# A change to a kernel

A Trainium2 kernel in Tile. Each change is traced through the code before it is run; then its result is given, and at the end why.

## The inputs

From the reference program:

~~~python
D_MODEL = 1024
BATCH = 1
SEQ = 512
DEPTH = 1
N_META = 16
BLOCK = 128
META_PAD = BLOCK - N_META
RET_HEADS = 4
RET_DK = D_MODEL // 8
RET_DV = D_MODEL // 4
DIFF_HEADS = 8
DIFF_HD = D_MODEL // 16
DIFF_VD = 2 * DIFF_HD
CONV_WIDTH = D_MODEL
CONV_K = 3
N_BRANCH = 3
BRANCH_W = D_MODEL
D_FF = 4 * D_MODEL
EPS = 1e-6
NEG_INF = -1e30
IN_WIDTHS = (RET_HEADS * RET_DK, RET_HEADS * RET_DK, RET_HEADS * RET_DV, RET_HEADS * RET_DV,
             2 * DIFF_HEADS * DIFF_HD, 2 * DIFF_HEADS * DIFF_HD, DIFF_HEADS * DIFF_VD,
             CONV_WIDTH, CONV_WIDTH, CONV_WIDTH, N_BRANCH * D_MODEL)
D_IN = sum(IN_WIDTHS)
CHUNK = 64
Q_BLOCK = 128
SB_HEADS = 8
SB_HEAD_DIM = 64
GLA_HEADS = 4
GLA_HEAD_DK = 128
GLA_HEAD_DV = 256
GATE_RANK = 16
GATE_TAU = 16.0
D_FF_2 = 2816
CONV_W = 3
N_BRANCHES = 2
SB_WIDTH = SB_HEADS * SB_HEAD_DIM
GLA_K_WIDTH = GLA_HEADS * GLA_HEAD_DK
GLA_V_WIDTH = GLA_HEADS * GLA_HEAD_DV
_drawn_inputs = setup_inputs
def setup_inputs(seed=0):
    out = dict(first_inputs(seed))
    for name, value in second_inputs(seed + 1).items():
        if name != "x":
            out[name + "_2"] = value
    return out
def setup_inputs(seed=0):
    import zlib
    import numpy as np
    out = dict(_drawn_inputs(seed))
    spreads = {}
    factors = {'diff_subln_w': 4.377,
     'gla_head_norm_2': 5.211,
     'norm_mix_post_2': 3.504,
     'norm_ffn_pre_2': 3.202,
     'conv_b_2': 5.115,
     'norm_ffn_post_2': 4.911}
    for name, (base, spread) in spreads.items():
        noise = np.random.default_rng([zlib.crc32(name.encode()), seed]).standard_normal(out[name].shape)
        drawn = base * np.exp(spread * noise) if base else spread * noise
        out[name] = __import__('jax').numpy.asarray(drawn.astype(out[name].dtype))
    for name, factor in factors.items():
        out[name] = (out[name] * factor).astype(out[name].dtype)
    return out
~~~

## The kernel

This version passes the check below. Parts that the changes do not touch are left out, as marked.

~~~python
import math
from collections import deque
from contextlib import ExitStack
import numpy as np
import concourse.bass as bass
import concourse.tile as tile
from concourse import mybir
from concourse._compat import with_exitstack
F32 = mybir.dt.float32
F32R = mybir.dt.float32r
U32 = mybir.dt.uint32
AF = mybir.ActivationFunctionType
ALU = mybir.AluOpType
P = 128
DM = 1024
SEQ = 512
META = 16
LT = META + SEQ
EPS = 1e-6
NCH = DM // P
DFF2 = 2816
NF2 = DFF2 // P
LAM_INIT = 0.8 - 0.6 * math.exp(0.0)
DIFF_HD = 64
_VECS = [("norm1", 8), ("norm2", 8), ("final", 8), ("conv", 24), ("subln", 1),
# ... lines 26 to 31 left out
NV = _o
_SLABS = [("rq", 2), ("rk", 2), ("rv", 4), ("rg", 4), ("dq", 4), ("dk", 4), ("dv", 4),
# ... lines 34 to 42 left out
NSLAB = _o
LW = 7 * 64 + P
_CONSTS = [("ident", P), ("ret", 4 * LT), ("dist", LT), ("tri", P),
# ... lines 46 to 50 left out
NC_ = _o
# ... lines 52 to 54 left out
XR = [(META, SEQ)]
NBIG = 16
NSTK = 6
NATT = 7
NROW = 6
NBLK = 5
JO = [0, 512, 896, 1152]
@with_exitstack
def hybrid_then_sb_gla_kernel(ctx, tc, xT, meta2T, vecs, lamv, consts, wlr, wgk, slabs, yT):
    nc = tc.nc
    V, S, G = nc.vector, nc.scalar, nc.gpsimd
    class InOrder:
        def matmul(self, *a, **k):
            return tc.keep_in_program_order(nc.tensor.matmul(*a, **k))
        def transpose(self, *a, **k):
            return tc.keep_in_program_order(nc.tensor.transpose(*a, **k))
    T = InOrder()
    PSUM = bass.MemoryType.PSUM
    cp = ctx.enter_context(tc.tile_pool(name="cp", bufs=1))
    wp = ctx.enter_context(tc.tile_pool(name="wp", bufs=2))
    bigp = ctx.enter_context(tc.tile_pool(name="bigp", bufs=1))
    sp = ctx.enter_context(tc.tile_pool(name="sp", bufs=2))
    pmm = ctx.enter_context(tc.tile_pool(name="pmm", bufs=2, space=PSUM))
    plg = ctx.enter_context(tc.tile_pool(name="plg", bufs=2, space=PSUM))
    pms = ctx.enter_context(tc.tile_pool(name="pms", bufs=2, space=PSUM))
    dramp = ctx.enter_context(tc.tile_pool(name="dramp", bufs=1, space=bass.MemoryType.DRAM))
    n_ = [0]
    def nm(s):
        n_[0] += 1
        return f"{s}_{n_[0]}"
    def big(dt=F32):
        return bigp.tile([P, 2, LT], dt, tag="big", name=nm("big"), bufs=NBIG)
    def stk(dt=F32):
        return bigp.tile([P, 2, LT], dt, tag="stk", name=nm("stk"), bufs=NSTK)
    def att(dt=F32):
        return bigp.tile([P, 2, LT], dt, tag="att", name=nm("att"), bufs=NATT)
    def flat(t, n):
        return t.rearrange("p a n -> p (a n)")[:, :n]
    def flat2(t):
        return [t[:, :LT], t[:, LT:2 * LT]]
    def row(name, n=LT, dt=F32):
        return sp.tile([P, LT], dt, tag="row", name=nm(name), bufs=NROW)[:, :n]
    def blk(name, dt=F32):
        return sp.tile([P, 1376], dt, tag="blk", name=nm(name), bufs=NBLK)
    def small(shape, tag, bufs=2):
        return sp.tile(shape, F32, tag=tag, name=nm(tag), bufs=bufs)
    def mm():
        return pmm.tile([P, 512], F32, tag="mm", name=nm("mm"))
    def lg():
        return plg.tile([P, 2, 512], F32, tag="lg", name=nm("lg"))
    def ms():
        return pms.tile([P, 512], F32, tag="ms", name=nm("ms"))
    wide, halves = [False], deque()
    def bank():
        if not wide[0]:
            return mm()
        if not halves:
            halves.extend((mm(), ms()))
        return halves.popleft()
    def widen(on):
        wide[0] = on
        halves.clear()
    def mul(eng, out, a, b):
        eng.tensor_tensor(out=out, in0=a, in1=b, op=ALU.mult)
    def add(eng, out, a, b):
        eng.tensor_tensor(out=out, in0=a, in1=b, op=ALU.add)
    def two(ap):
        return ap.rearrange("p (a n) -> p a n", a=2)
    S.preload_act_table_set("natural_log_exp_and_others")
    class Act:
        def __init__(self, n=4):
            self.hi = [big(F32R) for _ in range(n)]
            self.lo = [big(F32R) for _ in range(n)]
        def __call__(self, kc):
            return self.hi[kc // 2][:, kc % 2, :], self.lo[kc // 2][:, kc % 2, :]
    def split(t, hi, lo):
        S.copy(hi, t)
        V.tensor_tensor(out=lo, in0=t, in1=hi.bitcast(F32), op=ALU.subtract)
    def split_w(t, w, hi, lo):
        S.activation(hi, t, AF.Copy, scale=w)
        V.scalar_tensor_tensor(lo, t, w, hi.bitcast(F32), op0=ALU.mult, op1=ALU.subtract)
    def load(src, kc, cols):
        n = kc * cols
        raw = wp.tile([P, 1024], F32, tag="raw", name=nm("raw"), bufs=2)
        hi = wp.tile([P, 1024], F32R, tag="whi", name=nm("whi"), bufs=3)
        lo = wp.tile([P, 1024], F32R, tag="wlo", name=nm("wlo"), bufs=3)
        nc.sync.dma_start(raw[:, :n], src)
        S.copy(hi[:, :n], raw[:, :n])
        V.tensor_tensor(out=lo[:, :n], in0=raw[:, :n], in1=hi[:, :n].bitcast(F32), op=ALU.subtract)
        return (hi[:, :n].rearrange("p (k c) -> p k c", k=kc), lo[:, :n].rearrange("p (k c) -> p k c", k=kc))
    def piece(name, i, kc=8, cols=P):
        return load(slabs[2 * SOFF[name] + i, :, :kc * cols], kc, cols)
# ... lines 147 to 160 left out
    def late(ws, act, ranges):
        todo = [(w, bank(), s, n) for w in ws for s, n in ranges]
        kcn = ws[0][0].shape[1]
        for kcs in (range(kcn - 1), (kcn - 1,)):
            for (wh, wl), p, s, n in todo:
                for kc in kcs:
                    ah, al = act(kc)
                    T.matmul(p[:, :n], wh[:, kc, :], ah[:, s:s + n], start=kc == 0, stop=False)
                    T.matmul(p[:, :n], wh[:, kc, :], al[:, s:s + n], start=False, stop=False)
                    T.matmul(p[:, :n], wl[:, kc, :], ah[:, s:s + n], start=False, stop=kc == kcn - 1)
        return [p[:, :n] for _, p, s, n in todo]
    def prods(name, first, act, s, n, kc=8):
        yield from late([piece(name, first, kc=kc), piece(name, first + 1, kc=kc)], act, [(s, n)])
        for c in range(2, NCH):
            yield prod(piece(name, first + c, kc=kc), act, s, n)
    def run(parts):
        while True:
            try:
                next(parts)
            except StopIteration as e:
                return e.value
    def prod(w, act, s, n, j=0):
        return run(prod_parts(w, act, s, n, j))
    work = deque()
    def fill(n):
        while n > 0 and work:
            try:
                next(work[0])
                n -= 1
            except StopIteration:
                work.popleft()
    def share(n, i, k):
        fill(n * (i + 1) // k - n * i // k)
    def projT(w, act, ranges, j=0):
        for s, n in ranges:
            yield prod(w, act, s, n, j), s, n
    def rsqrt(out, ms_):
        S.activation(out, ms_, AF.Ln, bias=epsc)
        S.activation(out, out, AF.Exp, scale=-0.5)
    def sigmoid(out, t):
        S.activation(out, t, AF.Exp, scale=-1.0)
        S.activation(out, out, AF.Ln, bias=1.0)
        S.activation(out, out, AF.Exp, scale=-1.0)
    class Ssq:
        def __init__(self, n):
            self.acc, self.n, self.first = row("ssq"), n, True
        def add(self, t, scale=1.0, eng=None):
            if self.first:
                S.activation(self.acc[:, :self.n], t, AF.Square, scale=scale)
                self.first = False
            else:
                sq = row("sq", self.n)
                S.activation(sq, t, AF.Square, scale=scale)
                add(eng or V, self.acc[:, :self.n], self.acc[:, :self.n], sq)
        def mean(self, s, n):
            ps = ms()
            T.matmul(ps[:, :n], ones_dm, self.acc[:, s:s + n], start=True, stop=True)
            return ps[:, :n]
    def pr(t, c):
        return t[c // 2][:, c % 2, :]
    def xs(t, c):
        return t[c // 2][:, c % 2, META:]
    def rtile(name):
        return cp.tile([P, LT], F32, tag="rstd", name=name, bufs=2)
    xin = [att() for _ in range(4)]
    vec = cp.tile([P, NV], F32, tag="vec", name="vec")
    nc.sync.dma_start(vec, vecs)
    first = []
    for k in range(2):
        first.append([wp.tile([P, 1024], dt, tag=tag, name=nm(tag), bufs=bufs)
                      for dt, tag, bufs in ((F32, "raw", 2), (F32R, "whi", 3), (F32R, "wlo", 3))])
    def load_x(c):
        nc.sync.dma_start(pr(xin, c), xT[:, c, :])
        split_w(pr(xin, c), vcol("norm1", c), *h1(c))
    def load_half(k, half):
        raw, hi, lo = (t[:, 512 * half:512 * half + 512] for t in first[k])
        nc.sync.dma_start(raw, slabs[2 * SOFF["cc"] + k, :, 512 * half:512 * half + 512])
        split(raw, hi, lo)
    def vcol(name, i=0):
        o = VOFF[name] + i
        return vec[:, o:o + 1]
    ones_dm = cp.tile([P, P], F32, tag="ones_dm", name="ones_dm")
    G.memset(ones_dm, 1.0 / DM)
    ones_eps = cp.tile([P, P], F32, tag="ones_eps", name="ones_eps")
    G.memset(ones_eps, EPS / DM)
    eps2c = cp.tile([P, 1], F32, tag="eps2c", name="eps2c")
    G.memset(eps2c, EPS * EPS)
    ones_vd = cp.tile([P, P], F32, tag="ones_vd", name="ones_vd")
    G.memset(ones_vd, 1.0 / P)
    epsc = cp.tile([P, 1], F32, tag="epsc", name="epsc")
# ... lines 251 to 270 left out
    def stats1():
        psq = lg()
        for a in range(2):
            T.matmul(psq[:, a, :264], ones_dm, sq1.acc[:, 264 * a:264 * a + 264], start=True, stop=True)
        rsqrt(two(R1), psq[:, :, :264])
        mul(V, R1s, R1, R1)
    def const(name, tag=None):
        o, w = COFF[name]
        t = cp.tile([P, w], F32, tag="c_" + (tag or name), name="c_" + name)
        nc.sync.dma_start(t, consts[:, o:o + w])
        return t
    convA = Act()
    widen(True)
    for j in range(4):
# ... lines 285 to 302 left out
        for k in range(2):
# ... lines 304 to 306 left out
            if j == 0:
                if k == 0:
                    stats1()
                mul(V, u[:, W0:], u[:, W0:], R1s[:, W0:])
            V.tensor_scalar_mul(y, u[:, 14:14 + SEQ], vcol("conv", c))
            V.scalar_tensor_tensor(y, u[:, 15:15 + SEQ], vcol("conv", 8 + c), y, op0=ALU.mult, op1=ALU.add)
            V.scalar_tensor_tensor(y, u[:, 16:16 + SEQ], vcol("conv", 16 + c), y, op0=ALU.mult, op1=ALU.add)
            mul(G, y, y, R1[:, META:])
        for k in range(2):
# ... lines 316 to 333 left out
    neglam = cp.tile([P, 1], F32, tag="neglam", name="neglam")
    lv4 = lv.rearrange("p (a d) -> p a d", a=4)
    mul(V, lprod, lv4[:, 0::2, :], lv4[:, 1::2, :])
    V.reduce_sum(lsum, lprod, axis=mybir.AxisListType.X)
    S.activation(lsum, lsum, AF.Exp)
    V.tensor_scalar(neglam, lsum[:, 1:2], lsum[:, 0:1], -LAM_INIT, op0=ALU.subtract, op1=ALU.add)
    subw = cp.tile([P, 1], F32, tag="subw", name="subw")
    S.mul(subw, vcol("subln"), 1.0 - LAM_INIT)
    dacc = [dramp.tile([P, LT], F32, tag=f"dacc{i}", name=f"dacc{i}") for i in range(NCH)]
    dgate = [dramp.tile([P, LT], F32, tag=f"dgate{i}", name=f"dgate{i}") for i in range(2 * NCH)]
    def q_stack(t, s0):
        qA = stk(F32R)
        for m in range(2):
            own, other = slice(64 * m, 64 * m + 64), slice(64 - 64 * m, 128 - 64 * m)
            S.copy(qA[own, m, s0:], t[own, s0:])
            V.tensor_tensor(out=qA[other, m, s0:], in0=t[own, s0:], in1=qA[own, m, s0:].bitcast(F32), op=ALU.subtract)
        return qA
    def k_stack(t):
        kH, kL = stk(F32R), row("klo", LT, F32R)
        for m in range(2):
            own, other = slice(64 * m, 64 * m + 64), slice(64 - 64 * m, 128 - 64 * m)
            S.copy(kH[own, m, :], t[own])
            V.tensor_tensor(out=kL[own], in0=t[own], in1=kH[own, m, :].bitcast(F32), op=ALU.subtract)
            S.copy(kH[other, m, :], t[own])
        return kH, kL
    def qk_parts(out, name, c, act, R, ranges, scale=None):
        w = piece(name, c)
        for s, n in ranges:
            ps = yield from prod_parts(w, act, s, n)
            if scale is None:
                mul(V, out[:, s:s + n], ps, R[:, s:s + n])
            else:
                V.scalar_tensor_tensor(out[:, s:s + n], ps, scale, R[:, s:s + n], op0=ALU.mult, op1=ALU.mult)
            yield
    def branch_parts(c, bname, act, dst):
        a = row("a", SEQ)
        ps = yield from prod_parts(piece(bname, c), act, META, SEQ)
        S.copy(a, ps)
        nc.sync.dma_start(dst[:, META:], a)
        yield
# ... lines 374 to 391 left out
    def gates_beside(n):
        work.extend(gate_parts(*gates.popleft()) for _ in range(n))
    def meta_stack(rows, t, low):
        S.copy(rows[:META], t)
        S.copy(rows[96 - low:96 - low + META], t)
        V.tensor_tensor(out=rows[low:low + META], in0=t, in1=rows[:META].bitcast(F32), op=ALU.subtract)
# ... lines 398 to 446 left out
    def ret_values(h, b):
# ... lines 448 to 461 left out
        rsqrt(rs, mv[:, 1:2])
        V.tensor_scalar(hd["out"][:, b, :], po, mv[:, 0:1], rs, op0=ALU.subtract, op1=ALU.mult)
    def ret_out_parts(h):
        rn = rets.pop(h)["out"]
# ... lines 466 to 481 left out
    def diff_parts(c):
# ... lines 483 to 489 left out
        vm = hd["vm"] = sp.tile([P, P], F32R, tag="qp", name=nm("vm"), bufs=3)
# ... lines 491 to 499 left out
        pt = ms()
        T.transpose(pt[:META, :P], tv[:, :META], ident)
        G.memset(vm.bitcast(F32), 0.0)
        meta_stack(vm, pt[:META, :P], 32)
        yield from parts
        hd["kH"], hd["kL"] = k_stack(t)
        heads[c] = hd
    def diff_logits(c, qb, m, st):
        hd = heads[c]
        if qb == 0 and m == 0:
            hd["tab"], hd["mt"] = row("dtab"), small([P, 4, META], "mt")
            S.mul(hd["tab"], dist, 2.0 ** (2 - c))
        nk = META + P * (qb + 1)
        q0 = META + P * qb
        if m == 0:
            st["p"], st["sm"] = att(), small([P, 4], "sm", 4)
        t, sm = st["p"][:, m, :], st["sm"]
        rows = slice(64 * m, 64 * m + 64)
        lt = lg()
        if nk <= 512:
            parts = [(lt[:, 0, :nk], 0, nk)]
            src, dst, dt = lt[:, 0, :nk], t[:, :nk], hd["tab"][:, 384 - P * qb:]
        else:
            parts = [(lt[:, 0, :264], 0, 264), (lt[:, 1, :264], 264, 264)]
            src, dst, dt = lt[:, :, :264], two(t), two(hd["tab"])
        for o, k0, kn in parts:
            T.matmul(o, hd["q"][:, m, q0:q0 + P], hd["kH"][:, m, k0:k0 + kn], start=True, stop=False)
            T.matmul(o, hd["q"][rows, m, q0:q0 + P], hd["kL"][rows, k0:k0 + kn], start=False, stop=True)
        V.tensor_tensor_reduce(dst, src, dt, scale=-0.125, scalar=3.0e38, op0=ALU.add, op1=ALU.min,
                               accum_out=sm[:, m:m + 1])
        S.activation(t[:, :nk], t[:, :nk], AF.Exp, bias=sm[:, m:m + 1], scale=-1.0, accum_out=sm[:, 2 + m:3 + m])
        if m == 1:
            t0 = st["p"][:, 0, :]
            V.reciprocal(sm[:, 2:4], sm[:, 2:4])
            mul(V, sm[:, 3:4], sm[:, 3:4], neglam)
            V.tensor_scalar_mul(t[:, :nk], t[:, :nk], sm[:, 3:4])
            V.scalar_tensor_tensor(t0[:, :nk], t0[:, :nk], sm[:, 2:3], t[:, :nk], op0=ALU.mult, op1=ALU.add)
            G.tensor_copy(hd["mt"][:, qb, :], t0[:, :META])
    def diff_transpose(c, qb, st):
        hd, prob = heads[c], st["p"][:, 0, :]
        if qb == 0:
            hd["aT"] = [blk("aT", F32R), blk("aT", F32R)]
        pt = ms()
        for j in range(qb + 1):
            T.transpose(pt[:, P * j:P * (j + 1)], prob[:, META + P * j:META + P * (j + 1)], ident)
        for j in range(0, qb + 1, 2):
            n = min(2, qb + 1 - j)
            o, step = JO[j] + P * (qb - j), 384 if j == 0 else P
            hi, lo = (t[:, o:o + 2 * step].rearrange("p (j q) -> p j q", j=2)[:, :n, :P] for t in hd["aT"])
            split(pt[:, P * j:P * (j + n)].rearrange("p (j q) -> p j q", j=n), hi, lo)
    def diff_meta(c):
        hd = heads[c]
        pt = ms()
        for qb in range(4):
            T.transpose(pt[:META, P * qb:P * (qb + 1)], hd["mt"][:, qb, :], ident)
        am = att(F32R)[:, 0, :SEQ]
        G.memset(am[:96].bitcast(F32), 0.0)
        meta_stack(am, pt[:META, :], 64)
        hd["am"] = am
    def diff_values(c):
        hd = heads[c]
        pa = hd["pa"] = ms()
        T.matmul(pa, hd["vm"][:96], hd["am"][:96], start=True, stop=False)
        for j in range(4):
            w, o = slice(JO[j], JO[j] + SEQ - P * j), pa[:, P * j:]
            T.matmul(o, hd["v"][:, 0, j], hd["aT"][0][:, w], start=False, stop=False)
            T.matmul(o, hd["v"][:, 0, j], hd["aT"][1][:, w], start=False, stop=False)
            T.matmul(o, hd["v"][:, 1, j], hd["aT"][0][:, w], start=False, stop=j == 3)
        fin = hd["fin"] = att()
        S.activation(fin[:, 0, :SEQ], pa, AF.Square)
    def diff_norm(c):
        hd = heads.pop(c)
        pa, sq, y = hd["pa"], hd["fin"][:, 0, :SEQ], hd["fin"][:, 1, :SEQ]
        pn = ms()
        T.matmul(pn, ones_vd, sq, start=True, stop=True)
        rsqrt(sq, pn)
        V.scalar_tensor_tensor(y, pa, subw, sq, op0=ALU.mult, op1=ALU.mult)
        hi, lo = diffA(c)
        split(y, hi[:, META:], lo[:, META:])
    run(ret_parts(0))
    for h in range(4):
        if h < 3:
            work.append(ret_parts(h + 1))
        if h == 0:
            work.extend(branch_parts(c, "wb2", convA, dacc[c]) for c in range(NCH))
        else:
            work.append(ret_out_parts(h - 1))
            gates_beside((0, 2, 2, 4)[h])
        if h == 3:
            work.append(diff_parts(0))
        n = (24, 16, 16, 18)[h]
        todo = [(ret_weights, 0), (ret_weights, 1)] + [(ret_values, b) for b in range(4)]
        for i, (f, x) in enumerate(todo):
            f(h, x)
            share(n, i, len(todo))
        fill(100)
    work.append(ret_out_parts(3))
    fill(1)
    ahead = {}
    for m in range(2):
        diff_logits(0, 0, m, ahead)
        fill(1)
    for c in range(NCH):
        n = 0
        if c + 1 < NCH:
            work.append(diff_parts(c + 1))
            n += 6
        if c == 0:
            work.extend(branch_parts(i, "wb0", retA, dgate[NCH + i]) for i in range(NCH))
            n += 17
        else:
            gates_beside(2 if c < 7 else 4)
            n += 4 if c < 7 else 8
        for qb in range(4):
            cur, ahead = ahead, {}
            nxt = (c, qb + 1) if qb < 3 else (c + 1, 0)
            while nxt[0] < NCH and nxt[0] not in heads:
                fill(1)
            if nxt[0] < NCH:
                diff_logits(*nxt, 0, ahead)
            share(n - 3 * (c == 7), 2 * qb, 8)
            if nxt[0] < NCH:
                diff_logits(*nxt, 1, ahead)
            if qb == 0 and c > 0:
                diff_values(c - 1)
            diff_transpose(c, qb, cur)
            share(n - 3 * (c == 7), 2 * qb + 1, 8)
            if qb == 0 and c > 0:
                diff_norm(c - 1)
        fill(100 if c + 1 < NCH else 1)
        diff_meta(c)
    fill(1)
    diff_values(NCH - 1)
    fill(1)
    diff_norm(NCH - 1)
    fill(100)
    widen(True)
    mA = Act()
    pss = prods("wb1", 0, diffA, META, SEQ)
    for c in range(NCH):
        g, a = row("g", SEQ), row("a", SEQ)
        nc.sync.dma_start(g, dgate[c][:, META:])
        nc.sync.dma_start(a, dacc[c][:, META:])
        mul(V, g, g, next(pss))
        add(V, g, g, a)
        hi, lo = mA(c)
        split(g, hi[:, META:], lo[:, META:])
    x2 = [stk() for _ in range(4)]
    for c in range(NCH):
        nc.sync.dma_start(xs(x2, c), xT[:, c, META:])
    h2 = Act()
    sq2 = Ssq(SEQ)
    for c, ps in enumerate(prods("wo1", 0, mA, META, SEQ)):
        a = xs(x2, c)
        add(V, a, a, ps)
        hi, lo = h2(c)
        split_w(a, vcol("norm2", c), hi[:, META:], lo[:, META:])
        sq2.add(a)
    Rf = rtile("Rf")[:, :SEQ]
    wfm = cp.tile([P, NCH], F32, tag="wfm", name="wfm")
    mul(V, wfm, vec[:, VOFF["final"]:VOFF["final"] + NCH], vec[:, VOFF["mixpre"]:VOFF["mixpre"] + NCH])
    meta2 = row("meta2", NCH * META).rearrange("p (c n) -> p c n", c=NCH)
    for sl in range(4):
        uA = Act()
        for f in range(8):
            (ps, s, n), = projT(piece("up1", 8 * sl + f), h2, XR)
            if sl == 0 and f == 0:
                rsqrt(Rf, sq2.mean(0, SEQ))
            r = row("r", SEQ)
            S.activation(r, ps, AF.Relu)
            mul(V, r, r, Rf)
            S.activation(r, r, AF.Square)
            hi, lo = uA(f)
            split(r, hi[:, META:], lo[:, META:])
        if sl == 3:
            hn = Act()
            nc.sync.dma_start(meta2, meta2T)
            sqx, sqf = Ssq(SEQ), Ssq(LT)
        for c, ps in enumerate(prods("dn1", 8 * sl, uA, META, SEQ)):
            a = xs(x2, c)
            add(V, a, a, ps)
            if sl == 3:
                hi, lo = hn(c)
                split_w(a, wfm[:, c:c + 1], hi[:, META:], lo[:, META:])
                split_w(meta2[:, c, :], vcol("mixpre", c), hi[:, :META], lo[:, :META])
                sqx.add(a)
                if c == 0:
                    S.activation(sqf.acc[:, META:], a, AF.Square, scale=vcol("final", c))
                    S.activation(sqf.acc[:, :META], meta2[:, c, :], AF.Square)
                else:
                    sq = row("sq")
                    S.activation(sq[:, META:], a, AF.Square, scale=vcol("final", c))
                    S.activation(sq[:, :META], meta2[:, c, :], AF.Square)
                    add(V, sqf.acc, sqf.acc, sq)
    keep = [dramp.tile([P, SEQ], F32, tag=f"keep{i}", name=f"keep{i}") for i in range(16)]
    def final_norm():
        r1 = row("r1", SEQ)
        rsqrt(r1, sqx.mean(0, SEQ))
        for c in range(NCH):
            a = xs(x2, c)
            V.scalar_tensor_tensor(a, a, vcol("final", c), r1, op0=ALU.mult, op1=ALU.mult)
            nc.sync.dma_start(keep[c], a)
    def cload(dst, name, w):
        o, _ = COFF[name]
        nc.sync.dma_start(dst, consts[:, o:o + w])
    KB = [(P * i, P) for i in range(4)] + [(SEQ, META)]
    R2 = rtile("R2")
    def stats2():
        fm = lg()
        for a in range(2):
            T.matmul(fm[:, a, :264], ones_dm, sqf.acc[:, 264 * a:264 * a + 264], start=True, stop=False)
            f = META if a == 0 else 0
            T.matmul(fm[:, a, f:264], ones_eps, sqx.acc[:, 264 * a + f - META:264 * a + 264 - META], start=False, stop=True)
        S.activation(R2[:, :META], fm[:, 0, :META], AF.Ln, bias=epsc)
        S.activation(R2[:, META:264], fm[:, 0, META:264], AF.Ln, bias=eps2c)
        S.activation(R2[:, 264:], fm[:, 1, :264], AF.Ln, bias=eps2c)
        S.activation(R2, R2, AF.Exp, scale=-0.5)
    lrw = load(wlr, 8, P)
    lr = row("lr")
    G.memset(lr, 1.0)
    for ps, (s, n) in zip(late([lrw], hn, H528), H528):
        S.copy(lr[:16, s:s + n], ps[:16, :])
    stats2()
    mul(V, lr[:16], lr[:16], R2[:16])
    wgks = row("wgk", 512)
    nc.sync.dma_start(wgks[:17, :], wgk)
    final_norm()
    mall_t, lmask_t = stk(F32R), stk()
    lmask = flat(lmask_t, LW)
    cload(lmask, "lmask", LW)
    tmp = flat(att(), 8 * P)
    cload(tmp, "mall", 8 * P)
    S.copy(flat(mall_t, 8 * P), tmp)
    mall = flat(mall_t, 8 * P).rearrange("p (l t) -> p l t", l=8)
    tri = cp.tile([P, P], F32R, tag="tri", name="tri")
    tmp = row("tri", P)
    cload(tmp, "tri", P)
    S.copy(tri, tmp)
    negones = cp.tile([P, P], F32R, tag="negones", name="negones")
    S.activation(negones, ones_vd, AF.Copy, scale=-float(P))
    glA = Act()
    gla, gsd = {}, {}
    def gla_parts(h):
        hd = {}
        qk = stk()
        hd["q"], hd["k"] = qk[:, 0, :], qk[:, 1, :]
        v = hd["v"] = blk("v")[:, :1280].rearrange("p (t f) -> p t f", t=5)
        vt = [row("vt"), row("vt")]
        for k in range(2):
            yield from qk_parts(vt[k], "gv", 2 * h + k, hn, R2, H528)
        for k, (name, scale) in enumerate((("gq", P ** -0.5), ("gk", None))):
            parts = qk_parts(hd[name[1]], name, h, hn, R2, H528, scale)
            yield next(parts)
            tokens_first(v, vt[k], k)
            yield from parts
        gla[h] = hd
    def tokens_first(v, vt, k):
        pt = ms()
        for t in range(4):
            T.transpose(pt[:, P * t:P * (t + 1)], vt[:, P * t:P * (t + 1)], ident)
        S.copy(v[:, :4, P * k:P * (k + 1)], pt.rearrange("p (t f) -> p t f", t=4))
        pt = ms()
        T.transpose(pt[:META, :P], vt[:, SEQ:], ident)
        S.copy(v[:META, 4, P * k:P * (k + 1)], pt[:META, :P])
    def gla_gates(h):
        ga = flat(att(), 640).rearrange("p (t d) -> p t d", t=5)
        gs = gsd[h] = blk("gs", F32R)[:, :1280].rearrange("p (a t d) -> p a t d", a=2, t=5)
        pg, pg2 = ms(), ms()
        for i, (s, n) in enumerate(KB):
            o = pg[:n, P * i:P * (i + 1)] if i < 4 else pg2[:n, :P]
            T.matmul(o, lr[:17, s:s + n], wgks[:17, P * h:P * (h + 1)], start=True, stop=True)
        for src, dst in ((pg.rearrange("p (t d) -> p t d", t=4), ga[:, :4, :]), (pg2[:META, :P], ga[:META, 4, :])):
            S.activation(dst, src, AF.Abs)
            S.activation(dst, dst, AF.Exp, scale=-1.0)
            S.activation(dst, dst, AF.Ln, bias=1.0)
            V.scalar_tensor_tensor(dst, src, 0.0, dst, op0=ALU.min, op1=ALU.subtract)
        split(ga[:, :4, :], gs[:, 0, :4, :], gs[:, 1, :4, :])
        split(ga[:META, 4, :], gs[:META, 0, 4, :], gs[:META, 1, 4, :])
    def gla_decays(h, i):
        hd = gla[h]
        s, n = KB[i]
        ghi, glo_ = gsd[h][:n, 0, i, :], gsd[h][:n, 1, i, :]
        qc, kc_ = hd["q"][:, s:s + n], hd["k"][:, s:s + n]
        F, aq, ak = (flat(att(), 1024).rearrange("p (l t) -> p l t", l=8) for _ in range(3))
        qp, dl = small([P, P], "qp", 3), small([P, 1], "dl", 3)
        pe = lg()
        if n == P:
            for b in range(2):
                src = mall[:, 4 * b:4 * b + 4, :]
                T.matmul(pe[:, b, :], ghi, src, start=True, stop=False)
                T.matmul(pe[:, b, :], glo_, src, start=False, stop=True)
            S.activation(F, pe.rearrange("p b (l t) -> p (b l) t", l=4), AF.Exp)
            mul(V, aq[:, :7], F[:, :7], qc.unsqueeze(1).to_broadcast([P, 7, P]))
            mul(G, ak[:, :4], F[:, :4], kc_.unsqueeze(1).to_broadcast([P, 4, P]))
            mul(V, ak[:, 4:], F[:, 4:], kc_.unsqueeze(1).to_broadcast([P, 4, P]))
            mul(V, qp[:, :64], F[:, 7, :64], qc[:, :64])
            V.tensor_scalar_mul(qp[:, 64:], aq[:, 0, 64:], F[:, 7, 63:64])
            G.tensor_scalar_mul(ak[:, 7, :64], ak[:, 0, :64], F[:, 0, P - 1:P])
            mul(V, dl, F[:, 7, 63:64], F[:, 0, P - 1:P])
        else:
            pev = pe[:, 0, :5 * n].rearrange("p (l t) -> p l t", l=5)
            T.matmul(pev, ghi, mall[:n, 3:8, :n], start=True, stop=False)
            T.matmul(pev, glo_, mall[:n, 3:8, :n], start=False, stop=True)
            S.activation(F[:, 3:8, :n], pev, AF.Exp)
            mul(V, aq[:, 3:7, :n], F[:, 3:7, :n], qc.unsqueeze(1).to_broadcast([P, 4, n]))
            mul(V, ak[:, 3:7, :n], F[:, 3:7, :n], kc_.unsqueeze(1).to_broadcast([P, 4, n]))
            mul(V, qp[:, :n], F[:, 7, :n], qc)
        hd[i] = aq, ak, qp, dl
    def gla_weights(h, i):
        hd = gla[h]
        s, n = KB[i]
        aq, ak, qp, dl = hd.pop(i)
        pl = lg()
        def later(ap, l):
            w = 64 >> l
            return ap.rearrange("p (b two w) -> p b two w", two=2, w=w)[:, :, 1, :]
        def packed(ap, l):
            return ap[:n, 64 * l:64 * l + n // 2].rearrange("p (b w) -> p b w", w=64 >> l)
        lvs = list(range(7)) if n == P else [3, 4, 5, 6]
        for l in lvs:
            T.matmul(packed(pl[:, 0, :], l), ak[:, l, :n], later(aq[:, l, :n], l), start=True, stop=True)
        T.matmul(pl[:n, 1, :n], hd["k"][:, s:s + n], hd["q"][:, s:s + n], start=True, stop=True)
        at_ = small([P, P], "at")
        G.memset(at_, 0.0)
        for l in lvs:
            V.copy_predicated(later(at_[:n, :n], l), packed(lmask, l).bitcast(U32), packed(pl[:, 0, :], l))
        V.copy_predicated(at_[:n, :n], lmask[:n, 448:448 + n].bitcast(U32), pl[:n, 1, :n])
        kn_ = None
        if n == P:
            pk = ms()
            T.transpose(pk[:, :P], ak[:, 7, :], ident)
            kn_ = small([P, P], "kn")
            S.copy(kn_, pk[:, :P])
        hd[i] = at_, kn_, qp, dl
    def gla_values(h, i):
        hd = gla[h]
        s, n = KB[i]
        at_, kn_, qp, dl = hd.pop(i)
        v, on = hd["v"], hd["on"]
        po = ms()
        if i > 0:
            T.matmul(po[:n, :256], qp[:, :n], hd["state"], start=True, stop=False)
        T.matmul(po[:n, :256], at_[:n, :n], v[:n, i, :], start=i == 0, stop=True)
        ss = small([P, 2], "ss")
        S.activation(on[:n, i, :], po[:n, :256], AF.Square, accum_out=ss[:n, 0:1])
        S.activation(ss[:n, 1:2], ss[:n, 0:1], AF.Ln, bias=epsc[:n], scale=1.0 / 256)
        S.activation(ss[:n, 1:2], ss[:n, 1:2], AF.Exp, scale=-0.5)
        S.activation(on[:n, i, :], po[:n, :256], AF.Copy, scale=ss[:n, 1:2])
        if n == P:
            pst = ms()
            T.matmul(pst[:, :256], kn_, v[:, i, :], start=True, stop=True)
            nst = small([P, 256], "state")
            if i == 0:
                S.copy(nst, pst[:, :256])
            else:
                V.scalar_tensor_tensor(nst, hd["state"], dl, pst[:, :256], op0=ALU.mult, op1=ALU.add)
            hd["state"] = nst
    def gla_out_parts(h):
        on = gla.pop(h)["on"]
        for k in range(2):
            c = 2 * h + k
            y, sg = row("y"), row("sg")
            yield from qk_parts(y, "gr", c, hn, R2, H514)
            sigmoid(sg[:, W0:], y[:, W0:])
            mul(G, y[:, W0:], y[:, W0:], sg[:, W0:])
            pt = lg()
            for i, (s, n) in enumerate(KB):
                dst = pt[:, 0, s:s + n] if i < 4 else pt[:, 1, :n]
                T.transpose(dst, on[:n, i, P * k:P * (k + 1)], ident[:n, :n])
            for a, b, src in ((W0, SEQ, pt[:, 0, W0:]), (SEQ, LT, pt[:, 1, :META])):
                V.scalar_tensor_tensor(y[:, a:b], src, vcol("ghn", k), y[:, a:b], op0=ALU.mult, op1=ALU.mult)
            hi, lo = glA(c)
            split(y[:, W0:], hi[:, W0:], lo[:, W0:])
    sbA = Act(2)
    sb = {}
    vsb = {}
    def sb_v_parts(i):
        v = vsb[i] = blk("v")[:, :1280].rearrange("p (t f) -> p t f", t=5)
        vt = [row("vt"), row("vt")]
        yield from qk_parts(vt[0], "sbv", 2 * i, hn, R2, H528)
        parts = qk_parts(vt[1], "sbv", 2 * i + 1, hn, R2, H528)
        yield next(parts)
        tokens_first(v, vt[0], 0)
        yield from parts
        yield
        tokens_first(v, vt[1], 1)
    def sb_qk_parts(g):
        hd = {"acc": [None, None]}
        t = row("qk")
        yield from qk_parts(t, "sbq", g, hn, R2, H528, 0.125)
        hd["q"] = q_stack(t, 0)
        t = row("qk")
        yield from qk_parts(t, "sbk", g, hn, R2, H528)
        hd["kH"], hd["kL"] = k_stack(t)
        sb[g] = hd
    WO = [832, 432, 160, 16, 0]
    def cuts(N):
        return [(0, 264), (264, 264)] if N > 512 else [(0, N)]
    def sb_logits(g, kb, maps):
        hd = sb[g]
        s0, kn = KB[kb]
# ... lines 901 to 911 left out
        def maps_of(ap):
            return two(ap) if nm_ == 2 or N > 512 else ap
        W = nm_ * N
# ... lines 915 to 918 left out
        S.activation(maps_of(lt), z, AF.Abs)
        S.activation(lt, lt, AF.Exp, scale=-1.0)
        S.activation(lt, lt, AF.Ln, bias=1.0)
        if kn < P:
            G.memset(st, 0.0)
        V.scalar_tensor_tensor(maps_of(st[:kn]), z, 0.0, maps_of(lt), op0=ALU.max, op1=ALU.add)
        V.scalar_tensor_tensor(maps_of(ls), z, 0.0, maps_of(lt), op0=ALU.min, op1=ALU.subtract)
# ... lines 926 to 980 left out
    def glo_parts(c):
        a = row("a")
        w = piece("glo", c)
        for s, n in H514:
            ps = yield from prod_parts(w, glA, s, n)
            S.copy(a[:, s:s + n], ps)
            yield
        nc.sync.dma_start(dacc[c][:, W0:], a[:, W0:])
    def gate2_parts(c, name):
        a = row("gt")
        yield from qk_parts(a, name, c, hn, R2, H514)
        sigmoid(a[:, W0:], a[:, W0:])
        if name == "m1":
            b = row("a")
            nc.sync.dma_start(b[:, W0:], dacc[c][:, W0:])
            mul(G, a[:, W0:], a[:, W0:], b[:, W0:])
            nc.sync.dma_start(dacc[c][:, W0:], a[:, W0:])
        else:
            nc.sync.dma_start(dgate[NCH + c][:, W0:], a[:, W0:])
    def upto(parts):
        while parts in work:
            fill(1)
    gates = deque((c, n) for n in ("m0", "m1") for c in range(NCH))
    def gates_beside(n):
        work.extend(gate2_parts(*gates.popleft()) for _ in range(n))
# ... lines 1006 to 1066 left out
    def merge(c):
        gt, a = merged[c]
        add(G if c < NCH - 1 else V, gt[:, W0:], gt[:, W0:], a[:, W0:])
        hi, lo = m2(c)
        split(gt[:, W0:], hi[:, W0:], lo[:, W0:])
# ... lines 1072 to 1090 left out
    def mix_prod(w, c, i):
        mix_of(prod(w, m2, *H514[i]), c, i)
    def mix_of(ps, c, i):
        s, n = H514[i]
        a = pr(mix, c)[:, s:s + n]
        S.activation(a, ps, AF.Copy, scale=vcol("mixpost", c))
        sqm[i].add(ps, eng=G if i == 0 or c != 4 else V)
    def mix_norm(i):
        r3 = row("r3", H514[i][1])
        rsqrt(r3, sqm[i].mean(0, H514[i][1]))
        return r3
    def mix_chain(c, i, r3):
        s, n = H514[i]
        a, b = pr(mix, c)[:, s:s + n], pr(hb, c)[:, s:s + n]
        mul(V, a, a, r3)
        add(G if i == 0 or c in (1, 3, 5) else V, b, b, a)
        hi, lo = hf(c)
        split_w(b, vcol("ffnpre", c), hi[:, s:s + n], lo[:, s:s + n])
        sqh[i].add(b, eng=G)
    def stats4(i):
        s, n = H514[i]
        rsqrt(R4[:, s:s + n], sqh[i].mean(0, n))
# ... lines 1113 to 1127 left out
    def tail_conv(u, y, f):
        V.tensor_scalar(y, u[:, 14:14 + SEQ], vcol("conv2", f), vcol("convb2", f), op0=ALU.mult, op1=ALU.add)
        V.scalar_tensor_tensor(y, u[:, 15:15 + SEQ], vcol("conv2", 22 + f), y, op0=ALU.mult, op1=ALU.add)
        V.scalar_tensor_tensor(y, u[:, 16:16 + SEQ], vcol("conv2", 44 + f), y, op0=ALU.mult, op1=ALU.add)
        S.activation(y, y, AF.Gelu_apprx_tanh)
        mul(G, y, y, R4[:, META:])
    u4 = flat2(blk("u")) + flat2(blk("u"))
    def up(f, w, i):
        s, n = H514[i]
        ps = prod(w, hf, s, n)
        return lambda: mul(V, u4[f][:, s:s + n], ps, R4[:, s:s + n])
# ... lines 1139 to 1199 left out
    HX = [(META, 256), (META + 256, 256)]
    sqe = [Ssq(n) for _, n in HX]
    tc.keep_in_program_order(S.preload_act_table_set("natural_log_exp_and_others"))
    def out_prod(w, c, i):
        out_of(prod(w, aA, *HX[i]), c, i)
    def out_of(ps, c, i):
        s, n = HX[i]
        a = pr(facc, c)[:, s:s + n]
        add(V, a, a, ps)
        sqe[i].add(a)
    def out_norm(i):
        r5 = row("r5", HX[i][1])
        rsqrt(r5, sqe[i].mean(0, HX[i][1]))
        return r5
    def out_chain(c, i, r5):
        s, n = HX[i]
        a = pr(facc, c)[:, s:s + n]
        V.scalar_tensor_tensor(a, a, vcol("ffnpost", c), r5, op0=ALU.mult, op1=ALU.mult)
        add(G if c % 2 else V, a, a, pr(hb, c)[:, s:s + n])
        if c % 2:
            nc.sync.dma_start(yT[:, c - 1:c + 1, s - META:s - META + n], facc[c // 2][:, :, s:s + n])
# ... lines 1221 to 1237 left out
def _cols(a):
    a = np.asarray(a, np.float32)
    return np.ascontiguousarray(a.reshape(-1, P).T)
def _slab(w):
    k, n = w.shape
    return w.reshape(k // 1024, 8, P, n // P, P).transpose(0, 3, 2, 1, 4).reshape(-1, P, 1024)
def _slabn(w):
    k, n = w.shape
    return w.reshape(k // 512, 4, P, n // 256, 256).transpose(3, 0, 2, 1, 4).reshape(-1, P, 1024)
def _tokT(a):
    return np.ascontiguousarray(a.T.reshape(NCH, P, -1).transpose(1, 0, 2))
# ... lines 1249 to 1275 left out
def _arrange(i):
# ... lines 1277 to 1308 left out
    slabs = np.concatenate([pieces[k] for k, _ in _SLABS], 0)
    v = {"norm1": f["norm1_w"][0], "norm2": f["norm2_w"][0], "final": f["final_norm_w"],
         "conv": f["conv_w"][0], "subln": f["diff_subln_w"][0], "mixpre": f["norm_mix_pre_2"][0],
         "mixpost": f["norm_mix_post_2"][0], "ffnpre": f["norm_ffn_pre_2"][0],
# ... lines 1313 to 1322 left out
def kernel(**inputs):
    import concourse.bacc as bacc
    from concourse.bass_utils import run_bass_kernel_spmd
    arrays = {k: np.ascontiguousarray(a) for k, a in _arrange(inputs).items()}
    nc = bacc.Bacc("TRN2", target_bir_lowering=False, num_devices=1)
    args = [nc.dram_tensor(k, a.shape, mybir.dt.from_np(a.dtype), kind="ExternalInput").ap() for k, a in arrays.items()]
    out = nc.dram_tensor("out_0_dram", (P, NCH, SEQ), F32, kind="ExternalOutput").ap()
    with tile.TileContext(nc) as tc:
        hybrid_then_sb_gla_kernel(tc, *args, out)
    r = run_bass_kernel_spmd(nc, [arrays], core_ids=[0])
    y = np.asarray(r.results[0]["out_0_dram"])
    return np.ascontiguousarray(y.transpose(2, 1, 0).reshape(1, SEQ, DM))
~~~

## The check

Each version is built for the chip and then run in the instruction-level simulator with its race detector on. The run must end, and the outputs must be finite and agree with the reference within bounds. A version can fail by a data race, a semaphore race, a deadlock, NaN or inf, wrong values, a read of memory that it has not written, or a refusal by the build. The simulator fills memory that was never written with NaN and refuses most reads of bytes that still belong to an earlier tile. Tile gives a tile its slot at its first write; tiles of one tag take their slots in the order in which the code first writes them, while other ready work may be reordered; a deadlock over slots is found when the kernel is built.

## Change 1, to the kernel above

~~~diff
--- before.py
+++ after.py
@@ -697,7 +697,7 @@
         rsqrt(r1, sqx.mean(0, SEQ))
         for c in range(NCH):
             a = xs(x2, c)
-            V.scalar_tensor_tensor(a, a, vcol("final", c), r1, op0=ALU.mult, op1=ALU.mult)
+            (G if c % 2 else V).scalar_tensor_tensor(a, a, vcol("final", c), r1, op0=ALU.mult, op1=ALU.mult)
             nc.sync.dma_start(keep[c], a)
     def cload(dst, name, w):
         o, _ = COFF[name]
~~~

### Trace

1. The diff has one hunk, in `final_norm`. `V.scalar_tensor_tensor(a, a, vcol("final", c), r1, ...)` becomes `(G if c % 2 else V).scalar_tensor_tensor(...)`. It touches `x2` (tag `stk`), `vec`, `r1` (tag `row`) and the DRAM tiles `keep[c]`. No tile, tag, shape, index, matmul or explicit semaphore changes.

2. Trips of the loop. `xs(t, c)` is `t[c // 2][:, c % 2, META:]`. At c = 0, VectorE works on `x2[0][:, 0, 16:528]`. At c = 1, GpSimdE works on `x2[0][:, 1, 16:528]`. At c = 4, VectorE has `x2[2][:, 0, 16:528]`, and at c = 7 GpSimdE has `x2[3][:, 1, 16:528]`. Each region is 128 x 512 fp32. Four trips move: 1, 3, 5 and 7.

3. Can the two engines meet in one byte? c = 0 and c = 1 share a tile, but the halves are elements 16..527 and 544..1055 of the row. These are disjoint. `r1` and `vec` are only read by the loop. This suspicion closes on `c % 2` in `xs`.

4. Who writes the operands first? `a` gets its last value from `add(V, a, a, ps)` in slice 3. It is then read by ScalarE in `split_w`, `sqx.add(a)` and the `AF.Square` into `sqf.acc` or `sq`. `r1` is written by ScalarE in `rsqrt(r1, sqx.mean(0, SEQ))`. `vec` arrives by `nc.sync.dma_start(vec, vecs)`. Tile records each of these accesses and makes the semaphores for a GpSimdE reader as for a VectorE one, so no read precedes its writer.

5. Does the store wait for the right engine? `nc.sync.dma_start(keep[c], a)` reads `a` immediately after the moved instruction in program order. The dependency follows the tile's access, so odd c waits on GpSimdE's completion. The Trainium skill's GPSIMD page warns that one Pool instruction does not order the eight cores before the next. Here each core touches its own 16 partitions, and no later Pool instruction in this loop reads what an earlier one wrote.

6. Could slots lock up? `mall_t, lmask_t = stk(F32R), stk()` come next. Six `stk` slots hold four `x2` tiles and two others. A recycled `x2` slot needs the eight stores, which need the eight multiplies. Nothing before them on GpSimdE, such as `G.memset(lr, 1.0)`, waits on a later `stk` tile. First-write order for `row` and `stk` is unchanged, since the multiply writes an existing tile. No cycle appears.

7. Is the memory legal for GpSimdE? It cannot touch PSUM. `a`, `vcol("final", c)` and `r1` are all in SBUF; only `rsqrt` reads the PSUM mean, on ScalarE. All three start at partition 0, so the two-quadrant rule is not met. Port sharing with VectorE costs time only.

8. Is the instruction legal for GpSimdE? It needs a `[P, 1]` pointer scalar and a second tensor input in one operation. Printed GpSimdE work is `G.memset`, `G.tensor_copy`, `tensor_tensor` through `mul(G, ...)` and `add(G, ...)`, and `G.tensor_scalar_mul(ak[:, 7, :64], ak[:, 0, :64], F[:, 0, P - 1:P])`. So a pointer scalar and a two-tensor form each pass separately. The fused form appears on VectorE alone.

9. The kernel balances engines closely around this form. `out_chain` keeps `V.scalar_tensor_tensor(a, a, vcol("ffnpost", c), r5, ...)` on VectorE for every c, while the very next line is `add(G if c % 2 else V, ...)`. `mix_chain` and `tail_conv` likewise give GpSimdE only plain `tensor_tensor` work. That pattern is consistent with a form the Pool slot does not take. It is evidence and not proof: the Trainium skill does not say whether the fused form is accepted there.

10. If the form were accepted, would the numbers hold? The formula is the same, `(a * w) * r1` in fp32, and the result goes to `keep[c]` whole. Wrong values have no source in the printed lines.

11. Weighing. Order, slots, regions and memory spaces all close. What stays open is whether the build accepts the fused scalar-and-tensor instruction on GpSimdE, first met at c = 1, before any simulation. A refusal there would precede every other failure. Partly hidden functions do not bear on this line. The forecast leans to a refusal by the build, with a pass as the close alternative.

Verdict before the run: the build refuses it (chance of passing: 40 in 100).

### Result

The version was refused by the build.

~~~text
ValueError: I-10297: Engine Pool is invalid for TensorScalarPtr instruction. Must be DVE. A scalar_tensor_tensor runs only on the Vector engine (DVE), and the compiler refuses the program. Use nc.vector.scalar_tensor_tensor
  line 1331, in kernel: hybrid_then_sb_gla_kernel(tc, *args, out)
  line 726, in hybrid_then_sb_gla_kernel: final_norm()
  line 700, in final_norm: (G if c % 2 else V).scalar_tensor_tensor(a, a, vcol("final", c), r1, op0=ALU.mult, op1=ALU.mult)
~~~

## Trying a fix

Step 8 found this fault. The message's Pool is `G`, and its TensorScalarPtr instruction is the `scalar_tensor_tensor` at line 700, refused at c = 1. The odd trips need forms that already run on `G`: `tensor_scalar_mul` with a pointer scalar, then `mul(G, ...)`.

~~~diff
--- before.py
+++ after.py
@@ -698,5 +698,9 @@
         for c in range(NCH):
             a = xs(x2, c)
-            (G if c % 2 else V).scalar_tensor_tensor(a, a, vcol("final", c), r1, op0=ALU.mult, op1=ALU.mult)
+            if c % 2:
+                G.tensor_scalar_mul(a, a, vcol("final", c))
+                mul(G, a, a, r1)
+            else:
+                V.scalar_tensor_tensor(a, a, vcol("final", c), r1, op0=ALU.mult, op1=ALU.mult)
             nc.sync.dma_start(keep[c], a)
     def cload(dst, name, w):
~~~

Both forms on `G` already pass in the kernel, and every operand is in SBUF. The product stays `(a * w) * r1`, and each core rereads only its own partitions. Four instructions are added, no tile or slot. `keep[c]` follows the second multiply through the dependency on `a`. A small risk remains from the changed schedule, since `r1` and the `x2` slots are released later; no cycle of waits is visible. Chance of passing: 94 in 100.

The patched version passed the check.

The run confirms that the builder takes `tensor_scalar_mul` and `mul` on `G` for odd c, and that the outputs stay within bounds in the simulator; the patched version was not run on a chip. The patch cures the fault for the check. GpSimdE keeps its four trips, and no order is added beyond the data dependency between the two multiplies. What it gives up is the single fused instruction on those trips.

## Why change 1 failed

The message itself states the deciding rule: `scalar_tensor_tensor` belongs to the Vector engine alone. Before the change the line was issued from `V` for all eight values of c, so the rule was never broken. `G.tensor_scalar_mul(ak[:, 7, :64], ...)` also takes a `[P, 1]` scalar and passes, so what is refused is the fused form, not the pointer scalar, whatever the instruction name suggests.

On a chip. The build refuses this version, so no program exists and nothing reaches a chip.

The trace in hindsight. The forecast was right, by the right cause. Step 8 found the place, and its "The fused form appears on VectorE alone" holds for the printed lines. Step 9 decided it from the pattern in `out_chain`, where the fused line stays on `V` and only the `add` alternates. It called that "evidence and not proof", so the rule itself was a guess until the message stated it.

Step 6 overstates one point, without effect on its conclusion: an `x2` tile holds two values of c, so a recycled `x2` slot needs the two stores of its own tile, not all eight. Step 4 is incomplete: `split_w` also reads `a` on VectorE, through `V.scalar_tensor_tensor(lo, t, w, ...)`.

The refusal settles the open doubt of steps 8 and 9. The closures on order, slots and values in steps 3, 5, 6 and 10 were never run for the failing version. The patched version, which gives the same four trips to GpSimdE, passed, and no second fault showed.

To carry over. When a change moves an instruction to another engine, check that the builder accepts that exact instruction form there; here `tensor_tensor` and `tensor_scalar_mul` passing on GpSimdE did not mean that `scalar_tensor_tensor` would.
